# A change to a kernel

A Trainium2 kernel in Tile. Each change is traced through the code before it is run; then its result is given, and at the end why.

## The inputs

From the reference program:

~~~python
D_MODEL = 2048
BATCH = 1
SEQ = 512
DEPTH = 1
D_MIX = D_MODEL
N_MIXERS = 4
MIX_W = D_MIX // N_MIXERS
IN_COLS = 6 * MIX_W
S5_GROUP_CH = 16
S5_GROUPS = MIX_W // S5_GROUP_CH
S5_STATE = 64
CONV_WIDTH = 31
LRU_HEADS = 8
LRU_HEAD_DIM = MIX_W // LRU_HEADS
LRU_CONV_WIDTH = 4
LRU_C = 8.0
POOL_WINDOWS = (2, 4, 8, 16)
POOL_GROUP_W = MIX_W // len(POOL_WINDOWS)
FFN_DIM = 5504
FFN_CONV_WIDTH = 3
EPS = 1e-6
kernel_name = "hybrid_parallel_s5_conformer_rglru_pool"
_first_inputs = setup_inputs
_narrow_inputs = setup_inputs
~~~

The reference program's inputs, by name, type and shape:

~~~text
x: float32 [1, 512, 2048]
norm_mix_g: float32 [1, 2048]
w_in: float32 [1, 2048, 3072]
s5_lam_re: float32 [1, 32, 64]
s5_lam_im: float32 [1, 32, 64]
s5_log_step: float32 [1, 32]
s5_b_re: float32 [1, 32, 64, 16]
s5_b_im: float32 [1, 32, 64, 16]
s5_c_re: float32 [1, 32, 16, 64]
s5_c_im: float32 [1, 32, 16, 64]
s5_d: float32 [1, 512]
s5_w_glu: float32 [1, 512, 512]
s5_b_glu: float32 [1, 512]
cv_w_dw: float32 [1, 31, 512]
cv_b_dw: float32 [1, 512]
cv_ln_g: float32 [1, 512]
cv_ln_b: float32 [1, 512]
cv_w_pw: float32 [1, 512, 512]
cv_b_pw: float32 [1, 512]
lru_w_conv: float32 [1, 4, 512]
lru_b_conv: float32 [1, 512]
lru_w_r: float32 [1, 8, 64, 64]
lru_b_r: float32 [1, 512]
lru_w_i: float32 [1, 8, 64, 64]
lru_b_i: float32 [1, 512]
lru_lam: float32 [1, 512]
pool_w: float32 [1, 4, 128, 128]
pool_scale: float32 [1, 512]
w_out: float32 [1, 2048, 2048]
norm_ffn_g: float32 [1, 2048]
ffn_w_up: float32 [1, 2048, 11008]
ffn_w_dw: float32 [1, 3, 5504]
ffn_b_dw: float32 [1, 5504]
ffn_w_down: float32 [1, 5504, 2048]
norm_final_g: float32 [2048]
~~~

## The kernel

This version passes the check below.

~~~python
import numpy as np
import concourse.bacc as _bacc
import concourse.bass as bass
import concourse.tile as tile
from concourse import mybir
from concourse.bass_utils import run_bass_kernel_spmd as _run
F32 = mybir.dt.float32
F32R = mybir.dt.float32r
I32 = mybir.dt.int32
AF = mybir.ActivationFunctionType
ALU = mybir.AluOpType
ADD, SUB, MUL = ALU.add, ALU.subtract, ALU.mult
P = 128
D = 2048
S = 512
KT = D // P
MW = 512
FFN = 5504
NF = FFN // P
EPS = 1e-6
CW = 31
PACK = [
    ("g_ffn", 16), ("g_fin", 16), ("mask", 2),
    ("s5_d", 4), ("s5_b_glu", 4), ("cv_w", 4 * CW), ("cv_b", 4), ("ln_g", 4), ("ln_b", 4),
    ("b_pw", 4), ("lru_w", 16), ("lru_b", 4), ("lru_br", 4), ("lru_bi", 4), ("lru_lam", 4),
    ("pool_s", 4), ("f_w", 3 * NF), ("f_b", NF), ("rc", 16), ("eye", 128),
]
OFF = {}
_o = 0
for _n, _w in PACK:
    OFF[_n] = (_o, _w)
    _o += _w
NPACK = _o
NS = 272
MAGIC = 12582912.0
HALF1 = 22
class Kernel:
    def __init__(self, tc, a, out):
        self.tc, self.nc, self.a, self.out = tc, tc.nc, a, out
        self.gens = []
    def prm(self, name, i=0, n=1):
        o, _ = OFF[name]
        return self.par[:, o + i:o + i + n]
    def tt(self, out, x, y, op, eng=None):
        (eng or self.nc.vector).tensor_tensor(out, x, y, op=op)
    def stt(self, out, x, s, y, op0, op1):
        self.nc.vector.scalar_tensor_tensor(out, x, s, y, op0=op0, op1=op1)
    def ts(self, out, x, s0, s1, op0, op1=None, eng=None):
        eng = eng or self.nc.vector
        if op1 is None:
            eng.tensor_scalar(out, x, s0, None, op0=op0)
        else:
            eng.tensor_scalar(out, x, s0, s1, op0=op0, op1=op1)
    def act(self, out, x, f, scale=1.0, bias=0.0):
        self.nc.scalar.activation(out, x, f, scale=scale, bias=bias)
    def tmp(self, tag, w=512, dt=F32, pool=None):
        self.nt += 1
        return (pool or self.tp).tile([P, w], dt, tag=tag, name=f"{tag}_{self.nt}")
    def at(self, i, dt=F32R):
        self.nt += 1
        return self.ap.tile([P, S], dt, tag=f"A{i}", name=f"A{i}_{self.nt}")
    def mt(self, i, dt=F32):
        self.nt += 1
        return self.mp.tile([P, S], dt, tag=f"M{i}", name=f"M{i}_{self.nt}")
    def pa(self, w=512):
        self.nt += 1
        return self.psA.tile([P, w], F32, tag="a", name=f"pa{self.nt}")
    def pb(self, w=512):
        self.nt += 1
        return self.psB.tile([P, w], F32, tag="b", name=f"pb{self.nt}")
    def mm(self, ps, l, r, start, stop):
        self.nc.tensor.matmul(ps, lhsT=l, rhs=r, start=start, stop=stop)
    def mm3(self, ps, lh, ll, rh, rl, start, stop):
        self.mm(ps, lh, rh, start, False)
        self.mm(ps, lh, rl, False, False)
        self.mm(ps, ll, rh, False, stop)
    def split_to(self, hi, lo, src, scale=None):
        if scale is None:
            self.nc.scalar.copy(hi, src)
            self.tt(lo, src, hi.bitcast(F32), SUB)
        else:
            self.act(hi, src, AF.Copy, scale=scale)
            self.stt(lo, src, scale, hi.bitcast(F32), MUL, SUB)
    def split(self, src, tag):
        hi, lo = self.tmp(tag + "h", dt=F32R), self.tmp(tag + "l", dt=F32R)
        self.split_to(hi, lo, src)
        return hi, lo
    def plan(self, srcs):
        self.srcs, self.staged, self.used = srcs, {}, 0
    def stage_upto(self, n):
        n = min(n, len(self.srcs))
        while len(self.staged) < n:
            i = len(self.staged)
            with self.tc.high_priority(self.hp):
                raw = self.wp.tile([P, 1024], F32, tag="raw", name=f"raw{i}")
                src = self.srcs[i]
                dst = raw if src.ndim == 2 else raw.rearrange("p (k c)->p k c", k=src.shape[1])
                hi = self.wp.tile([P, 1024], F32R, tag="hi", name=f"hi{i}")
                lo = self.wp.tile([P, 1024], F32R, tag="lo", name=f"lo{i}")
                if i == 0:
                    for k in range(2):
                        c = slice(512 * k, 512 * k + 512)
                        self.nc.sync.dma_start(raw[:, c], src[:, k])
                        self.split_to(hi[:, c], lo[:, c], raw[:, c])
                else:
                    self.nc.sync.dma_start(dst, src)
                    self.split_to(hi, lo, raw)
            self.staged[i] = (hi, lo)
    def chunk(self):
        self.stage_upto(self.used + 2)
        c = self.staged[self.used]
        self.used += 1
        return c
    def add(self, gen, weight):
        self.gens.append((gen, weight))
    def pump(self, budget):
        idle = 0
        while budget > 0 and self.gens and idle < len(self.gens):
            g, w = self.gens.pop(0)
            self.gens.append((g, w))
            try:
                for n in range(w):
                    cost = next(g)
                    if cost is None:
                        idle += 1
                        break
                    idle = 0
                    budget -= cost
            except StopIteration:
                self.gens.pop()
                idle = 0
    def finish(self, gen):
        self.gens = [(g, w) for g, w in self.gens if g is not gen]
        for _ in gen:
            pass
    def rstd_bc(self, acc, n, dst):
        nc = self.nc
        ps = self.pb()
        for t in range(4):
            self.mm(ps[:, t:t + 1], acc[:, t * P:(t + 1) * P], self.ones[:, 0:1], True, True)
        r = self.tmp("tiny", 16, pool=self.cp)
        v, s, y, w = r[:, 0:4], r[:, 4:8], r[:, 8:12], r[:, 12:16]
        self.ts(v, ps[:, 0:4], 1.0 / n, EPS, MUL, ADD)
        self.act(s, v, AF.Sqrt)
        nc.vector.reciprocal(y, s)
        self.tt(w, y, y, MUL)
        self.tt(w, w, v, MUL)
        self.ts(w, w, -0.5, 1.5, MUL, ADD)
        self.tt(y, y, w, MUL)
        ps2 = self.pb()
        for t in range(4):
            self.mm(ps2[:, t * P:(t + 1) * P], y[:, t:t + 1].broadcast_to([P, P]), self.prm("eye", 0, 128), True, True)
        nc.scalar.copy(dst, ps2)
    def exp_acc(self, out, x, k, r, t, d, ki):
        self.ts(k, x, 1.4426950408889634, MAGIC, MUL, ADD)
        yield 400
        self.ts(k, k, MAGIC, None, SUB)
        self.stt(r, k, -0.693359375, x, MUL, ADD)
        yield 800
        self.stt(r, k, 2.12194440e-4, r, MUL, ADD)
        self.act(t, r, AF.Tanh, scale=0.5)
        self.ts(d, t, -1.0, 1.0, MUL, ADD)
        yield 800
        self.nc.vector.reciprocal(d, d)
        yield 1900
        self.stt(out, t, 1.0, d, ADD, MUL)
        self.ts(k, k, 127.0, 0.0, ADD, ALU.max)
        yield 800
        self.ts(k, k, 255.0, 8388608.0, ALU.min, MUL)
        self.nc.vector.tensor_copy(ki, k)
        yield 800
        self.tt(out, out, ki.bitcast(F32), MUL)
        yield 400
    def s5_prep(self):
        nc, a = self.nc, self.a
        V = nc.vector
        with self.tc.tile_pool(name="prep", bufs=1) as pp:
            cnt = [0]
            def T(w=NS, dt=F32):
                cnt[0] += 1
                return pp.tile([P, w], dt, name=f"pr{cnt[0]}")
            self.BB = [self.mt(12 + e).rearrange("p (r c)->p r c", r=2) for e in range(2)]
            self.CC = [self.mt(14 + e).rearrange("p (r c)->p r c", r=2) for e in range(2)]
            lam = pp.tile([P, 3, NS], F32, name="lamp")
            nc.sync.dma_start(lam, a["s5_lam"])
            bch = pp.tile([P, 2, 256], F32, name="bch")
            nc.sync.dma_start(bch, a["s5_bch"])
            bst = pp.tile([P, 2, 256], F32, name="bst")
            nc.sync.dma_start(bst, a["s5_bst"])
            cst = pp.tile([P, 2, 256], F32, name="cst")
            nc.sync.dma_start(cst, a["s5_cst"])
            lr, li, ls = lam[:, 0], lam[:, 1], lam[:, 2]
            k, r, t, d, st = T(), T(), T(), T(), T()
            ki = T(dt=I32)
            yield from self.exp_acc(st, ls, k, r, t, d, ki)
            ar, th = T(), T()
            self.tt(ar, lr, st, MUL)
            self.tt(th, li, st, MUL)
            yield 1200
            self.ts(k, th, 0.15915494309189535, MAGIC, MUL, ADD)
            self.ts(k, k, MAGIC, None, SUB)
            yield 800
            self.stt(th, k, -6.28125, th, MUL, ADD)
            self.stt(th, k, -1.9350051879882812e-3, th, MUL, ADD)
            yield 800
            self.stt(th, k, -3.0199159819e-7, th, MUL, ADD)
            self.ts(th, th, -3.1415925, 3.1415925, ALU.max, ALU.min)
            yield 800
            sn, sh = T(), T()
            self.act(sn, th, AF.Sin)
            self.act(sh, th, AF.Sin, scale=0.5)
            em, ea, q2 = T(), T(), T()
            self.act(t, ar, AF.Tanh, scale=0.5)
            self.ts(d, t, -1.0, 1.0, MUL, ADD)
            yield 400
            V.reciprocal(d, d)
            yield 1900
            self.stt(em, t, 2.0, d, MUL, MUL)
            self.ts(ea, em, 1.0, None, ADD)
            yield 800
            self.stt(q2, sh, 2.0, sh, MUL, MUL)
            cb = T()
            self.ts(cb, q2, -1.0, 1.0, MUL, ADD)
            yield 800
            br, bi, zr = T(), T(), T()
            self.tt(br, ea, cb, MUL)
            self.tt(bi, ea, sn, MUL)
            yield 800
            self.tt(zr, em, cb, MUL)
            self.tt(zr, zr, q2, SUB)
            yield 800
            den, cr, ci, w = T(), T(), T(), T()
            self.tt(den, lr, lr, MUL)
            self.tt(w, li, li, MUL)
            self.tt(den, den, w, ADD)
            yield 1200
            V.reciprocal(den, den)
            yield 1900
            self.tt(cr, zr, lr, MUL)
            self.tt(w, bi, li, MUL)
            self.tt(cr, cr, w, ADD)
            yield 1200
            self.tt(cr, cr, den, MUL)
            self.tt(ci, bi, lr, MUL)
            self.tt(w, zr, li, MUL)
            yield 1200
            self.tt(ci, ci, w, SUB)
            self.tt(ci, ci, den, MUL)
            yield 800
            pr, pi = br[:, 0:16], bi[:, 0:16]
            w1, w2 = T(16), T(16)
            for lev in range(8):
                nr, nni, ni = self.PW[:, lev, 0], self.PW[:, lev, 1], self.PW[:, lev, 2]
                self.tt(w1, pr, pr, MUL)
                self.tt(w2, pi, pi, MUL)
                self.tt(nr, w1, w2, SUB)
                self.stt(ni, pr, 2.0, pi, MUL, MUL)
                self.stt(nni, pr, -2.0, pi, MUL, MUL)
                pr, pi = nr, ni
                yield 600
            def cmul(o_r, o_i, xr, xi, yr, yi, wa):
                self.tt(o_r, xr, yr, MUL, nc.gpsimd)
                self.tt(wa, xi, yi, MUL, nc.gpsimd)
                self.tt(o_r, o_r, wa, SUB, nc.gpsimd)
                self.tt(o_i, xr, yi, MUL, nc.gpsimd)
                self.tt(wa, xi, yr, MUL, nc.gpsimd)
                self.tt(o_i, o_i, wa, ADD, nc.gpsimd)
            wa = T(256)
            BB = self.BB
            cmul(BB[1][:, 0], BB[1][:, 1], cr[:, 16:NS], ci[:, 16:NS], bch[:, 0], bch[:, 1], wa)
            yield 10
            cmul(BB[0][:, 0], BB[0][:, 1], br[:, 16:NS], bi[:, 16:NS], BB[1][:, 0], BB[1][:, 1], wa)
            yield 10
            v3 = lambda x: x.rearrange("p (j h)->p j h", h=16)
            bc = lambda x: x[:, 0:16].unsqueeze(2).broadcast_to([P, 16, 16])
            wb = v3(T(256))
            br2, bi2 = v3(T(256)), v3(T(256))
            cmul(br2, bi2, bc(cr), bc(ci), v3(bst[:, 0]), v3(bst[:, 1]), wb)
            yield 10
            CC = self.CC
            cl, cl2 = v3(CC[0][:, 1]), v3(CC[1][:, 1])
            cmul(v3(CC[0][:, 0]), cl, bc(br), bc(bi), v3(cst[:, 0]), v3(cst[:, 1]), wb)
            cmul(v3(CC[1][:, 0]), cl2, bc(br), bc(bi), v3(CC[0][:, 0]), cl, wb)
            nc.scalar.mul(cl, cl, -1.0)
            nc.scalar.mul(cl2, cl2, -1.0)
            yield 10
            b32 = pp.tile([P, 2, 16, 32], F32, name="b32")
            c32 = pp.tile([P, 2, 2, 16, 32], F32, name="c32")
            nc.gpsimd.memset(b32, 0.0)
            nc.gpsimd.memset(c32, 0.0)
            for gp in range(2):
                h, c = slice(64 * gp, 64 * gp + 64), slice(16 * gp, 16 * gp + 16)
                nc.scalar.copy(b32[h, 0, :, c], br2[h])
                nc.scalar.copy(b32[h, 1, :, c], bi2[h])
                nc.scalar.copy(c32[h, 0, 0, :, c], v3(cst[:, 0])[h])
                nc.scalar.mul(c32[h, 0, 1, :, c], v3(cst[:, 1])[h], -1.0)
                nc.scalar.copy(c32[h, 1, 0, :, c], v3(CC[0][:, 0])[h])
                nc.scalar.copy(c32[h, 1, 1, :, c], cl[h])
            ps = self.pb()
            for m in range(2):
                for j in range(16):
                    q, jj = divmod(j, 4)
                    o = ps[32 * jj:32 * jj + 32, 128 * m + 32 * q:128 * m + 32 * q + 32]
                    self.mm(o, b32[:, 0, j], c32[:, m, 0, j], True, False)
                    self.mm(o, b32[:, 1, j], c32[:, m, 1, j], False, True)
            yield 10
            for jj in range(4):
                rows = slice(32 * jj, 32 * jj + 32)
                for m, t, o in ((0, 0, 0), (1, 0, 64), (0, 1, 64)):
                    c0 = o + 32 * (jj % 2)
                    src = ps[rows, 128 * m:128 * m + 128].rearrange("p (q c)->p q c", q=4)
                    dh, dl = (x[rows, :, t, c0:c0 + 32] for x in (self.Dh, self.Dl))
                    nc.scalar.copy(dh, src)
                    self.tt(dl, src, dh.bitcast(F32), SUB)
                yield 600
    def s5_main(self):
        nc = self.nc
        sp = self.s5p
        for q in range(4):
            u = self.mixed[q]
            uh = sp.tile([P, 2, 256], F32R, tag="uh", name=f"uh{q}")
            ul = sp.tile([P, 2, 256], F32R, tag="ul", name=f"ul{q}")
            u3 = u.rearrange("p (t i)->p t i", t=2)
            nc.scalar.copy(uh, u3)
            self.tt(ul, u3, uh.bitcast(F32), SUB)
            yield 600
            bh = sp.tile([P, 2, 2, 2, 64], F32R, tag="bh", name=f"bh{q}")
            bl = sp.tile([P, 2, 2, 2, 64], F32R, tag="bl", name=f"bl{q}")
            for e in range(2):
                for gp in range(2):
                    m = self.prm("mask", gp)
                    self.ts(bh[:, e, :, gp], self.BB[e][:, :, 64 * q:64 * q + 64], m, None, MUL)
                    self.stt(bl[:, e, :, gp], self.BB[e][:, :, 64 * q:64 * q + 64], m, bh[:, e, :, gp].bitcast(F32), MUL, SUB)
                yield 800
            X = sp.tile([P, 4, 2, 257], F32, tag="X", name=f"X{q}")
            nc.gpsimd.memset(X[:, :, :, 0:1], 0.0)
            for jj in range(4):
                rows = slice(32 * jj, 32 * jj + 32)
                ps = self.pb().rearrange("p (r i)->p r i", r=2)
                for ri in range(2):
                    for e in range(2):
                        l_h, l_l = bh[rows, e, ri], bl[rows, e, ri]
                        self.mm3(ps[:, ri], l_h, l_l, uh[rows, e], ul[rows, e], e == 0, e == 1)
                nc.scalar.copy(X[:, jj, :, 1:257], ps)
                yield 10
            for lev, dd, up in [(l, 1 << l, True) for l in range(8)] + [(l, 1 << l, False) for l in range(6, -1, -1)]:
                if up:
                    tgt, srcs = slice(2 * dd, 257, 2 * dd), slice(dd, 257 - dd, 2 * dd)
                    n = 128 // dd
                else:
                    tgt, srcs = slice(3 * dd, 257, 2 * dd), slice(2 * dd, 257 - dd, 2 * dd)
                    n = 128 // dd - 1
                if n >= 100:
                    for jj in range(4):
                        j = 4 * q + jj
                        Tg, Y = X[:, jj, :, tgt], X[:, jj, :, srcs]
                        w = lambda c: self.PW[:, lev, c, j:j + 1]
                        self.stt(Tg, Y, w(0), Tg, MUL, ADD)
                        self.stt(Tg[:, 0], Y[:, 1], w(1), Tg[:, 0], MUL, ADD)
                        self.stt(Tg[:, 1], Y[:, 0], w(2), Tg[:, 1], MUL, ADD)
                        yield 950
                else:
                    Tg, Y = X[:, :, :, tgt], X[:, :, :, srcs]
                    js = slice(4 * q, 4 * q + 4)
                    l1 = self.PW[:, lev, 0, js].unsqueeze(2).unsqueeze(3).broadcast_to([P, 4, 2, n])
                    l2 = self.PW[:, lev, 1:3, js].rearrange("p t j->p j t").unsqueeze(3).broadcast_to([P, 4, 2, n])
                    w1 = self.tmp("bk1")[:, 0:8 * n].rearrange("p (j t n)->p j t n", j=4, t=2)
                    w2 = self.tmp("bk2")[:, 0:8 * n].rearrange("p (j t n)->p j t n", j=4, t=2)
                    self.tt(w1, Y, l1, MUL)
                    self.tt(w2, Y[:, :, ::-1, :], l2, MUL)
                    self.tt(Tg, Tg, w1, ADD)
                    self.tt(Tg, Tg, w2, ADD)
                    yield 4 * (100 + 8.3 * n)
            cp = self.Cpad
            for e in range(2):
                for gp in range(2):
                    hs = slice(64 * gp, 64 * gp + 64)
                    for par in range(2):
                        c0 = 64 * e + 32 * par + 16 * gp
                        s = self.CC[e][hs].rearrange("p r (q w t h)->p r q w t h", q=4, w=2, t=2)[:, :, q, :, par, :]
                        dh = cp[hs, 0].rearrange("p r (w t) c->p r w t c", t=2)[:, :, :, par, c0:c0 + 16]
                        dl = cp[hs, 1].rearrange("p r (w t) c->p r w t c", t=2)[:, :, :, par, c0:c0 + 16]
                        nc.gpsimd.tensor_copy(dh, s)
                        self.tt(dl, s, dh.bitcast(F32), SUB, nc.gpsimd)
            yield 10
            yq = self.tmp("bk1")
            for pair in range(2):
                ps = self.pb(256)
                r64 = slice(64 * pair, 64 * pair + 64)
                for t in range(2):
                    self.mm3(ps, self.Dh[r64, q, t], self.Dl[r64, q, t], uh[r64, t], ul[r64, t], t == 0, False)
                for par in range(2):
                    jj = 2 * pair + par
                    xh = sp.tile([P, 2, 256], F32R, tag="xh", name=f"xh{q}_{jj}")
                    xl = sp.tile([P, 2, 256], F32R, tag="xl", name=f"xl{q}_{jj}")
                    nc.scalar.copy(xh, X[:, jj, :, 0:256])
                    self.tt(xl, X[:, jj, :, 0:256], xh.bitcast(F32), SUB)
                    yield 610
                    for ri in range(2):
                        self.mm3(ps, cp[:, 0, ri, jj], cp[:, 1, ri, jj], xh[:, ri], xl[:, ri], False, par == 1 and ri == 1)
                yp = sp.tile([P, 256], F32, tag="yp", name=f"yp{q}_{pair}")
                nc.scalar.copy(yp, ps)
                for e in range(2):
                    nc.gpsimd.dma_start(yq[r64, 256 * e:256 * e + 256], yp[64 * e:64 * e + 64])
                yield 10
            y = self.tmp("bk2")
            self.stt(y.rearrange("p (i t)->p t i", t=2), u3, self.prm("s5_d", q), yq.rearrange("p (t i)->p t i", t=2), MUL, ADD)
            yield 663
            self.act(u, y, AF.Gelu_apprx_tanh)
            yield 10
        self.s5_done = True
    def square(self, ins):
        ps = [self.pb() for _ in range(4)]
        for k in range(4):
            if k % 2 == 0:
                wh, wl = self.chunk()
            xh, xl = ins(k)
            for o in range(4):
                c = slice((k % 2) * 512 + o * P, (k % 2) * 512 + o * P + P)
                self.mm3(ps[o], wh[:, c], wl[:, c], xh, xl, k == 0, k == 3)
        return ps
    def cv_in(self, c, pv, pg):
        hv, gg = self.tmp("cva"), self.tmp("cva")
        self.stt(hv, pv, 0.5, self.rstd, MUL, MUL)
        self.tt(gg, pg, self.rstd, MUL)
        self.act(gg, gg, AF.Tanh, scale=0.5)
        h = self.tmp("h")
        self.stt(h, gg, 1.0, hv, ADD, MUL)
        return (h,)
    def dwconv(self, acc, x, taps, name, c, bias):
        w = lambda d: self.prm(name, c * taps + taps - 1 - d)
        self.act(acc, x, AF.Identity, scale=w(0), bias=self.prm(bias, c))
        yield 10
        for d in range(1, taps):
            self.stt(acc[:, d:], x[:, 0:S - d], w(d), acc[:, d:], MUL, ADD)
            yield 663
    def cv_conv(self, c, h):
        acc = self.mt(4 + c)
        self.mixed[4 + c] = acc
        yield from self.dwconv(acc, h, CW, "cv_w", c, "cv_b")
    def cv_norm(self):
        nc = self.nc
        accs = self.mixed[4:8]
        s1 = self.tmp("cvb")
        self.tt(s1, accs[0], accs[1], ADD)
        for c in (2, 3):
            self.tt(s1, s1, accs[c], ADD)
            yield 600
        mu = self.pb()
        self.mm(mu, self.inv, s1, True, True)
        for c in range(4):
            self.tt(accs[c], accs[c], mu, SUB)
            yield 600
        s2 = self.tmp("cvb")
        nc.scalar.square(s2, accs[0])
        for c in range(1, 4):
            sq = self.tmp("cvc")
            nc.scalar.square(sq, accs[c])
            self.tt(s2, s2, sq, ADD)
            yield 600
        rs = self.tmp("cvb")
        self.rstd_bc(s2, MW, rs)
        yield 1000
        for c in range(4):
            t = self.tmp("cvc")
            self.tt(accs[c], accs[c], rs, MUL)
            g, b = self.half[:, 4 + c:5 + c], self.half[:, 8 + c:9 + c]
            self.act(t, accs[c], AF.Tanh, scale=g, bias=b)
            self.act(accs[c], accs[c], AF.Identity, scale=g, bias=b)
            self.stt(accs[c], t, 1.0, accs[c], ADD, MUL)
            yield 1200
    def lru_in(self, c, px, pg):
        x, g = self.tmp("h"), self.mt(8 + c)
        self.tt(x, px, self.rstd, MUL)
        self.tt(g, pg, self.rstd, MUL)
        self.act(g, g, AF.Gelu_apprx_tanh)
        self.mixed[8 + c] = g
        return (x,)
    def lru(self, c, x):
        nc = self.nc
        raw = self.tmp("swr", 256)
        nc.gpsimd.dma_start(raw[:, 0:P], self.a["lru_wr"][:, c])
        nc.gpsimd.dma_start(raw[:, P:], self.a["lru_wi"][:, c])
        wh, wl = self.tmp("swh", 256, F32R), self.tmp("swl", 256, F32R)
        self.split_to(wh, wl, raw)
        yield 300
        xc = self.tmp("l_x")
        yield from self.dwconv(xc, x, 4, "lru_w", c, "lru_b")
        xh, xl = self.split(xc, "lx")
        yield 600
        pr, pi = self.pb(), self.pb()
        self.mm3(pr, wh[:, 0:P], wl[:, 0:P], xh, xl, True, True)
        self.mm3(pi, wh[:, P:], wl[:, P:], xh, xl, True, True)
        r, i, a, z = (self.tmp(t) for t in ("l_r", "l_i", "l_a", "l_z"))
        self.act(r, pr, AF.Tanh, scale=0.5, bias=self.half[:, 12 + c:13 + c])
        self.act(i, pi, AF.Tanh, scale=0.5, bias=self.half[:, 16 + c:17 + c])
        yield 10
        lm, lp2 = self.lc[:, c:c + 1], self.lc[:, 4 + c:5 + c]
        self.act(a, r, AF.Exp, scale=lm, bias=lm)
        self.act(r, r, AF.Tanh, scale=lp2, bias=lp2)
        yield 10
        for _ in range(2):
            self.stt(z, a, 1.0, r, ADD, MUL)
            self.ts(a, z, -1.0, 1.0, MUL, ADD)
            yield 900
        self.act(r, r, AF.Sqrt)
        self.stt(xc, i, 1.0, xc, ADD, MUL)
        yield 600
        self.stt(r, a, 1.0, r, ADD, MUL)
        yield 600
        self.stt(xc, xc, 0.5, r, MUL, MUL)
        yield 600
        nc.vector.tensor_tensor_scan(z, a, xc, 0.0, op0=MUL, op1=ADD)
        yield 600
        g = self.mixed[8 + c]
        self.tt(g, z, g, MUL)
        yield 600
    def pool_in(self, c, px):
        x = self.tmp("h")
        self.tt(x, px, self.rstd, MUL)
        return (x,)
    def pool(self, c, x):
        nc = self.nc
        win = 2 << c
        cur = x
        for l in range(c + 1):
            d = 1 << l
            nx = self.tmp("l_z" if l % 2 else "l_a")
            nc.scalar.copy(nx[:, 0:d], cur[:, 0:d])
            self.tt(nx[:, d:], cur[:, d:], cur[:, 0:S - d], ADD)
            cur = nx
            yield 600
        h = win - 1
        self.tt(cur[:, 0:h], cur[:, 0:h], self.prm("rc", 0, h), MUL)
        self.tt(x[:, 0:h], cur[:, 0:h], x[:, 0:h], SUB)
        self.stt(x[:, h:], cur[:, h:], 1.0 / win, x[:, h:], MUL, SUB)
        self.mixed[12 + c] = x
        yield 800
    def pool_out(self, c, hi, lo):
        raw = self.tmp("swr", 256)
        self.nc.gpsimd.dma_start(raw[:, 0:P], self.a["pool_w"][c])
        wh, wl = self.tmp("swh", 256, F32R), self.tmp("swl", 256, F32R)
        self.split_to(wh[:, 0:P], wl[:, 0:P], raw[:, 0:P])
        xh, xl = self.split(self.mixed[12 + c], "lx")
        ps = self.pb()
        self.mm3(ps, wh[:, 0:P], wl[:, 0:P], xh, xl, True, True)
        self.split_to(hi, lo, ps, self.prm("pool_s", c))
    def consts(self):
        nc, h = self.nc, self.half
        self.ts(h[:, 0:4], self.prm("s5_b_glu", 0, 4), 0.5, None, MUL)
        self.ts(h[:, 4:8], self.prm("ln_g", 0, 4), 0.5, None, MUL)
        self.ts(h[:, 8:12], self.prm("ln_b", 0, 4), 0.5, None, MUL)
        self.ts(h[:, 12:16], self.prm("lru_br", 0, 4), 0.5, None, MUL)
        self.ts(h[:, 16:20], self.prm("lru_bi", 0, 4), 0.5, None, MUL)
        yield 500
        lam = self.prm("lru_lam", 0, 4)
        z = self.tmp("lsc", 48, pool=self.cp)
        v = [z[:, 4 * n:4 * n + 4] for n in range(12)]
        zi = self.tmp("lsi", 4, dt=I32, pool=self.cp)
        x, e, k, r, t, d, s, s2, p, m = v[:10]
        self.ts(m, lam, -1.0, 0.0, MUL, ALU.max)
        self.ts(x, lam, -1.0, None, MUL)
        self.tt(x, x, lam, ALU.min)
        yield 300
        yield from self.exp_acc(e, x, k, r, t, d, zi)
        self.ts(d, e, 2.0, None, ADD)
        nc.vector.reciprocal(d, d)
        self.tt(s, e, d, MUL)
        self.tt(s2, s, s, MUL)
        self.ts(p, s2, 1.0 / 17, 1.0 / 15, MUL, ADD)
        yield 600
        for c in (13, 11, 9, 7, 5, 3, 1):
            self.tt(p, p, s2, MUL)
            self.ts(p, p, 1.0 / c, None, ADD)
            yield 300
        self.tt(p, p, s, MUL)
        self.stt(m, p, 2.0, m, MUL, ADD)
        self.ts(self.lc[:, 0:4], m, -4.0, None, MUL)
        self.ts(self.lc[:, 4:8], m, 2.0, None, MUL)
        yield 500
    def main(self):
        tc, nc, a = self.tc, self.nc, self.a
        self.nt = 0
        self.hp = 2000
        self.bud = 4000
        self.s5_done = False
        with (
            tc.manual_schedule(engines={mybir.EngineType.SP}),
            tc.tile_pool(name="cp", bufs=1) as cp,
            tc.tile_pool(name="ap", bufs=1) as ap,
            tc.tile_pool(name="mp", bufs=1) as mp,
            tc.tile_pool(name="wp", bufs=2) as wp,
            tc.tile_pool(name="psA", bufs=4, space=bass.MemoryType.PSUM) as psA,
            tc.tile_pool(name="psB", bufs=4, space=bass.MemoryType.PSUM) as psB,
        ):
            self.cp, self.ap, self.mp, self.wp, self.psA, self.psB = cp, ap, mp, wp, psA, psB
            srcs = [a["w_a"][:, 2 * i:2 * i + 2] for i in range(8)]
            order = [t for c in range(4) for t in (c, 4 + c)]
            order += [t for c in range(4) for t in (8 + c, 12 + c)]
            order += [16 + c for c in range(4)]
            for t in order:
                srcs += [a["w_b"][t][:, 8 * h:8 * h + 8] for h in range(2)]
            wo = a["w_out"]
            gr1, gr2 = (8, 10, 12, 14), (4, 6, 0, 2)
            for q in range(4):
                srcs += [wo[:, k:k + 2, 512 * q:512 * q + 512] for k in gr1]
            srcs += [a[n][:, 2 * i:2 * i + 2] for n in ("cv_pw", "s5_glu") for i in range(2)]
            for q in range(4):
                srcs += [wo[:, k:k + 2, 512 * q:512 * q + 512] for k in gr2]
            halves = ((0, HALF1), (HALF1, NF))
            for f0, f1 in halves:
                for f in range(f0, f1):
                    for t in (f, NF + f):
                        srcs += [a["w_up"][t][:, 8 * h:8 * h + 8] for h in range(2)]
                for sw in range(2):
                    srcs += [a["w_down"][f * P:f * P + P, 1024 * sw:1024 * sw + 1024] for f in range(f0, f1)]
            self.plan(srcs)
            self.par = cp.tile([P, NPACK], F32, name="par")
            self.ones = cp.tile([P, 1], F32, name="ones")
            nc.vector.memset(self.ones, 1.0)
            self.inv = cp.tile([P, P], F32, name="inv")
            nc.vector.memset(self.inv, 1.0 / MW)
            self.half = cp.tile([P, 20], F32, name="half")
            self.lc = cp.tile([P, 8], F32, name="lc")
            self.rstd = cp.tile([P, S], F32, name="rstd")
            self.mixed = [None] * 16
            with tc.tile_pool(name="s5k", bufs=1) as s5k:
                self.PW = s5k.tile([P, 8, 3, 16], F32, name="PW")
                self.Dh = s5k.tile([P, 4, 2, P], F32R, name="Dh")
                self.Dl = s5k.tile([P, 4, 2, P], F32R, name="Dl")
                nc.gpsimd.memset(self.Dh.bitcast(F32), 0.0)
                nc.gpsimd.memset(self.Dl.bitcast(F32), 0.0)
                self.mixers(s5k)
            self.tail()
    def xload(self, kt):
        nc = self.nc
        with self.tc.high_priority(self.hp):
            x = self.mt(kt)
            nc.sync.dma_start(x, self.a["xT"][:, kt])
            self.hh[kt], self.hl[kt] = self.at(kt), self.at(16 + kt)
            self.split_to(self.hh[kt], self.hl[kt], x, self.gmix[:, kt:kt + 1])
            if kt == 0:
                nc.scalar.square(self.acc, x)
            else:
                q = self.tmp("sq")
                nc.scalar.square(q, x)
                self.tt(self.acc, self.acc, q, ADD, nc.gpsimd)
    def proj_tile(self, budget):
        ps = self.pa()
        for h in range(2):
            wh, wl = self.chunk()
            for k in range(8):
                kt = 8 * h + k
                c = slice(k * P, k * P + P)
                self.mm3(ps, wh[:, c], wl[:, c], self.hh[kt], self.hl[kt], kt == 0, kt == 15)
            if h == 0:
                self.pump(budget)
        return ps
    def mixers(self, s5k):
        tc, nc = self.tc, self.nc
        self.hh, self.hl = [None] * 16, [None] * 16
        with tc.tile_pool(name="tp0", bufs=2) as tp0:
            self.tp = tp0
            self.gmix = tp0.tile([P, 16], F32, name="gmix")
            nc.sync.dma_start(self.gmix, self.a["g_mix"])
            self.acc = self.tmp("acc")
            ps = [self.pa() for _ in range(4)]
            self.stage_upto(1)
            for kt in (0, 1):
                self.xload(kt)
            prep = None
            for i in range(8):
                if i < 7:
                    self.stage_upto(i + 2)
                    for kt in range(4 * i + 2, min(4 * i + 6, 16)):
                        self.xload(kt)
                if i == 3:
                    nc.sync.dma_start(self.par, self.a["par"])
                    prep = self.s5_prep()
                    self.add(prep, 1)
                wh, wl = self.chunk()
                for k, o in [(k, o) for k in range(2) for o in range(4)] if i < 7 else [(k, o) for o in range(4) for k in range(2)]:
                    kt = 2 * i + k
                    c = slice(k * S + o * P, k * S + o * P + P)
                    self.mm3(ps[o], wh[:, c], wl[:, c], self.hh[kt], self.hl[kt], kt == 0, kt == 15)
                if i == 6:
                    self.rstd_bc(self.acc, D, self.rstd)
                self.pump(3500)
            for q in range(4):
                u = self.mt(q)
                self.mixed[q] = u
                v = lambda x: x.rearrange("p (i t)->p t i", t=2)
                self.tt(u.rearrange("p (t i)->p t i", t=2), v(ps[q]), v(self.rstd), MUL)
            self.finish(prep)
        with (
            tc.tile_pool(name="tp", bufs=1) as tp,
            tc.tile_pool(name="tp2", bufs=2) as tp2,
            tc.tile_pool(name="tp4", bufs=4) as tp4,
            tc.tile_pool(name="s5p", bufs=1) as s5p,
        ):
            self.tp, self.s5p = tp, s5p
            many = {"cva": tp2, "cvb": tp2, "cvc": tp2, "h": tp4}
            base_tmp = self.tmp
            self.tmp = lambda tag, w=512, dt=F32, pool=None: base_tmp(tag, w, dt, pool or many.get(tag))
            self.Cpad = s5p.tile([P, 2, 2, 4, P], F32R, name="Cpad")
            nc.gpsimd.memset(self.Cpad.bitcast(F32), 0.0)
            s5, cv, lp = self.s5_main(), self.chain(0), self.chain(1)
            self.add(lp, 3)
            self.add(cv, 3)
            self.add(s5, 2)
            self.add(self.consts(), 1)
            self.inbox, self.done = [[], []], [0, 0]
            for n in range(12):
                c = n % 4
                fin, run = ((self.cv_in, self.cv_conv), (self.lru_in, self.lru), (self.pool_in, self.pool))[n // 4]
                ps = [self.proj_tile(self.bud) for _ in range(2 if n < 8 else 1)]
                self.until(n - 3)
                self.inbox[n >= 4].append((run, (c,) + fin(c, *ps)))
            self.until(12)
            self.out_proj(s5, cv)
            self.tmp = base_tmp
    def until(self, n):
        while self.done[0] < min(n, 4) or self.done[1] < n - 4:
            self.pump(500)
    def chain(self, i):
        while self.done[i] < (4, 8)[i]:
            if self.done[i] >= len(self.inbox[i]):
                yield None
                continue
            f, args = self.inbox[i][self.done[i]]
            yield from f(*args)
            self.done[i] += 1
        if i == 0:
            yield from self.cv_norm()
    def out_proj(self, s5, cv):
        tc, nc, a = self.tc, self.nc, self.a
        mh, ml = [None] * 16, [None] * 16
        for c in range(4):
            mh[8 + c], ml[8 + c] = self.at(c), self.at(4 + c)
            self.split_to(mh[8 + c], ml[8 + c], self.mixed[8 + c])
        self.x2 = [self.at(16 + d, F32) for d in range(16)]
        for d in range(16):
            nc.gpsimd.dma_start(self.x2[d], a["xT"][:, d])
        for c in range(4):
            mh[12 + c], ml[12 + c] = self.at(8 + c), self.at(12 + c)
            self.pool_out(c, mh[12 + c], ml[12 + c])
        def quad(q, order, budget):
            ps = [self.pa() for _ in range(4)]
            for n, k0 in enumerate(order):
                wh, wl = self.chunk()
                for k, o in [(k, o) for k in range(2) for o in range(4)] if n < 3 else [(k, o) for o in range(4) for k in range(2)]:
                    c = slice(k * S + o * P, k * S + o * P + P)
                    self.mm3(ps[o], wh[:, c], wl[:, c], mh[k0 + k], ml[k0 + k], n == 0 and k == 0, n == 3 and k == 1)
                self.pump(budget)
            return ps
        for q in range(4):
            ps = quad(q, (8, 10, 12, 14), self.bud)
            for o in range(4):
                self.tt(self.x2[4 * q + o], self.x2[4 * q + o], ps[o], ADD)
        self.finish(cv)
        def sin(base):
            def f(k):
                h, l = self.tmp("l_r" if k % 2 else "l_a", dt=F32R), self.tmp("l_i" if k % 2 else "l_z", dt=F32R)
                self.split_to(h, l, self.mixed[base + k])
                return h, l
            return f
        ps = self.square(sin(4))
        for c in range(4):
            self.act(self.mixed[4 + c], ps[c], AF.Identity, bias=self.prm("b_pw", c))
        self.finish(s5)
        ps = self.square(sin(0))
        for o in range(4):
            t = self.tmp("cva")
            self.act(t, ps[o], AF.Tanh, scale=0.5, bias=self.half[:, o:o + 1])
            self.stt(self.mixed[o], t, 1.0, self.mixed[o], ADD, MUL)
        for n, k in enumerate((4, 5, 6, 7, 0, 1, 2, 3)):
            mh[k], ml[k] = self.at(2 * n), self.at(2 * n + 1)
            self.split_to(mh[k], ml[k], self.mixed[k], 0.5 if k < 4 else None)
        self.quad = quad
    def tail(self):
        tc, nc, a = self.tc, self.nc, self.a
        self.gens = []
        with tc.tile_pool(name="bp", bufs=1) as bp, tc.tile_pool(name="fp", bufs=2) as fp:
            self.tp = fp
            h2, l2 = [], []
            acc = fp.tile([P, S], F32, tag="acc", name="acc2")
            for q in range(4):
                ps = self.quad(q, (4, 6, 0, 2), 0)
                for o in range(4):
                    d = 4 * q + o
                    x = self.x2[d]
                    self.tt(x, x, ps[o], ADD)
                    h2.append(bp.tile([P, S], F32R, name=f"h2_{d}"))
                    l2.append(bp.tile([P, S], F32R, name=f"l2_{d}"))
                    self.split_to(h2[d], l2[d], x, self.prm("g_ffn", d))
                    self.sumsq(acc, x, d == 0)
            rstd = self.cp.tile([P, S], F32, name="rstd2")
            self.rstd_bc(acc, D, rstd)
            acc = fp.tile([P, S], F32, tag="acc", name="acc3")
            for f0, f1 in ((0, HALF1), (HALF1, NF)):
                acts = []
                for f in range(f0, f1):
                    pp = []
                    for t in range(2):
                        ps = self.pa() if t == 0 else self.pb()
                        pp.append(ps)
                        for h in range(2):
                            wh, wl = self.chunk()
                            for k in range(8):
                                kt = 8 * h + k
                                c = slice(k * P, k * P + P)
                                self.mm3(ps, wh[:, c], wl[:, c], h2[kt], l2[kt], kt == 0, kt == 15)
                    n = f - f0
                    act = self.at(n, F32) if n < 16 else self.mt(n - 16)
                    g, c = self.mt(6 + f % 2), self.mt(8 + f % 2)
                    self.tt(g, pp[0], rstd, MUL)
                    self.act(c, g, AF.Identity, scale=self.prm("f_w", 3 * f + 2), bias=self.prm("f_b", f))
                    for d in (1, 2):
                        self.stt(c[:, d:], g[:, 0:S - d], self.prm("f_w", 3 * f + 2 - d), c[:, d:], MUL, ADD)
                    self.act(c, c, AF.Gelu_apprx_tanh)
                    self.tt(act, pp[1], rstd, MUL)
                    self.tt(act, act, c, MUL)
                    acts.append(act)
                for sw in range(2):
                    ps = [self.pa() if d < 4 else self.pb() for d in range(8)]
                    for n, f in enumerate(range(f0, f1)):
                        wh, wl = self.chunk()
                        ah, al = self.mt(10 + n % 3, F32R), self.mt(13 + n % 3, F32R)
                        self.split_to(ah, al, acts[n])
                        for d in range(8):
                            c = slice(d * P, d * P + P)
                            self.mm3(ps[d], wh[:, c], wl[:, c], ah, al, n == 0, f == f1 - 1)
                    for d in range(8):
                        x = self.x2[8 * sw + d]
                        self.tt(x, x, ps[d], ADD)
                        if f1 == NF:
                            self.sumsq(acc, x, sw == 0 and d == 0)
            self.rstd_bc(acc, D, rstd)
            for d in range(16):
                x = self.x2[d]
                self.stt(x, x, self.prm("g_fin", d), rstd, MUL, MUL)
                nc.sync.dma_start(self.out[:, d], x)
    def sumsq(self, acc, x, first):
        if first:
            self.nc.scalar.square(acc, x)
        else:
            q = self.tmp("sq")
            self.nc.scalar.square(q, x)
            self.tt(acc, acc, q, ADD)
def kernel(x, norm_mix_g, w_in, s5_lam_re, s5_lam_im, s5_log_step, s5_b_re, s5_b_im,
           s5_c_re, s5_c_im, s5_d, s5_w_glu, s5_b_glu, cv_w_dw, cv_b_dw, cv_ln_g, cv_ln_b,
           cv_w_pw, cv_b_pw, lru_w_conv, lru_b_conv, lru_w_r, lru_b_r, lru_w_i, lru_b_i,
           lru_lam, pool_w, pool_scale, w_out, norm_ffn_g, ffn_w_up, ffn_w_dw, ffn_b_dw,
           ffn_w_down, norm_final_g):
    f = lambda v: np.asarray(v)
    C = np.ascontiguousarray
    col = lambda v: f(v).reshape(-1, P).T
    taps = lambda v: f(v).reshape(f(v).shape[0], -1, P).transpose(2, 1, 0).reshape(P, -1)
    ch = np.arange(P)
    vals = {
        "g_ffn": col(norm_ffn_g[0]), "g_fin": col(norm_final_g),
        "mask": np.stack([(ch // 16) % 2 == 0, (ch // 16) % 2 == 1], 1),
        "s5_d": col(s5_d[0]), "s5_b_glu": col(s5_b_glu[0]), "cv_w": taps(cv_w_dw[0]), "cv_b": col(cv_b_dw[0]),
        "ln_g": col(cv_ln_g[0]), "ln_b": col(cv_ln_b[0]), "b_pw": col(cv_b_pw[0]),
        "lru_w": taps(lru_w_conv[0]), "lru_b": col(lru_b_conv[0]), "lru_br": col(lru_b_r[0]),
        "lru_bi": col(lru_b_i[0]), "lru_lam": col(lru_lam[0]), "pool_s": col(pool_scale[0]),
        "f_w": taps(ffn_w_dw[0]), "f_b": col(ffn_b_dw[0]),
        "rc": np.broadcast_to(1.0 / (np.arange(16) + 1.0), (P, 16)), "eye": np.eye(P),
    }
    par = C(np.concatenate([vals[n].astype(np.float32) for n, _ in PACK], 1))
    kt = lambda w: f(w).reshape(-1, P, f(w).shape[-1]).transpose(1, 0, 2)
    st = lambda v: f(v).reshape(16, P).T
    chl = lambda v: np.repeat(f(v).reshape(4, 8, 1, 64), 16, 2).reshape(4, P, 64).transpose(1, 0, 2).reshape(P, 256)
    ls = np.broadcast_to(f(s5_log_step[0])[:, None], (32, 64))
    s5_lam = C(np.stack([np.concatenate([st(v), chl(v)], 1) for v in (s5_lam_re[0], s5_lam_im[0], ls)], 1))
    bch = lambda v: f(v).reshape(4, 8, 64, 16).transpose(1, 3, 0, 2).reshape(P, 256)
    bst = lambda v: f(v).reshape(16, P, 16).transpose(1, 0, 2).reshape(P, 256)
    cst = lambda v: f(v).transpose(0, 2, 1).reshape(16, P, 16).transpose(1, 0, 2).reshape(P, 256)
    two = lambda g, x0, x1: C(np.stack([g(x0[0]), g(x1[0])], 1))
    def diag(w):
        o = np.zeros((P, 4, P), np.float32)
        for h in range(8):
            r = slice(64 * (h % 2), 64 * (h % 2) + 64)
            o[r, h // 2, r] = f(w)[h]
        return o
    tiles = lambda w: C(f(w).reshape(KT, P, -1, P).transpose(2, 1, 0, 3))
    ins = {
        "par": par, "g_mix": C(col(norm_mix_g[0])), "xT": C(kt(f(x)[0].T)), "w_a": C(kt(f(w_in)[0, :, :MW])), "w_b": tiles(f(w_in)[0, :, MW:]),
        "s5_lam": s5_lam, "s5_bch": two(bch, s5_b_re, s5_b_im), "s5_bst": two(bst, s5_b_re, s5_b_im),
        "s5_cst": two(cst, s5_c_re, s5_c_im), "s5_glu": C(kt(s5_w_glu[0])), "cv_pw": C(kt(cv_w_pw[0])),
        "lru_wr": diag(lru_w_r[0]), "lru_wi": diag(lru_w_i[0]), "pool_w": C(f(pool_w)[0]),
        "w_out": C(kt(w_out[0])), "w_up": tiles(ffn_w_up[0]), "w_down": C(f(ffn_w_down)[0]),
    }
    nc = _bacc.Bacc("TRN2", target_bir_lowering=False, num_devices=1)
    aps = {n: nc.dram_tensor(n, v.shape, F32, kind="ExternalInput").ap() for n, v in ins.items()}
    out = nc.dram_tensor("out", (P, KT, S), F32, kind="ExternalOutput").ap()
    with tile.TileContext(nc) as tc:
        Kernel(tc, aps, out).main()
    r = _run(nc, [ins], core_ids=[0])
    y = np.asarray(r.results[0]["out"])
    return C(y.transpose(1, 0, 2).reshape(D, S).T).reshape(1, S, D)
~~~

## The check

Each version is built for the chip and then run in the instruction-level simulator with its race detector on. The run must end, and the outputs must be finite and agree with the reference within bounds. A version can fail by a data race, a semaphore race, a deadlock, NaN or inf, wrong values, a read of memory that it has not written, or a refusal by the build. The simulator fills memory that was never written with NaN and refuses most reads of bytes that still belong to an earlier tile. Tile gives a tile its slot at its first write; tiles of one tag take their slots in the order in which the code first writes them, while other ready work may be reordered; a deadlock over slots is found when the kernel is built.

## Change 1, to the kernel above

~~~diff
--- before.py
+++ after.py
@@ -674,7 +674,7 @@
                     self.stage_upto(i + 2)
                     for kt in range(4 * i + 2, min(4 * i + 6, 16)):
                         self.xload(kt)
-                if i == 3:
+                if i == 2:
                     nc.sync.dma_start(self.par, self.a["par"])
                     prep = self.s5_prep()
                     self.add(prep, 1)
@@ -683,14 +683,16 @@
                     kt = 2 * i + k
                     c = slice(k * S + o * P, k * S + o * P + P)
                     self.mm3(ps[o], wh[:, c], wl[:, c], self.hh[kt], self.hl[kt], kt == 0, kt == 15)
-                if i == 6:
-                    self.rstd_bc(self.acc, D, self.rstd)
+                if i == 5:
+                    with tc.high_priority(self.hp):
+                        self.rstd_bc(self.acc, D, self.rstd)
                 self.pump(3500)
             for q in range(4):
                 u = self.mt(q)
                 self.mixed[q] = u
                 v = lambda x: x.rearrange("p (i t)->p t i", t=2)
                 self.tt(u.rearrange("p (t i)->p t i", t=2), v(ps[q]), v(self.rstd), MUL)
+            first = self.proj_tile(self.bud)
             self.finish(prep)
         with (
             tc.tile_pool(name="tp", bufs=1) as tp,
@@ -708,12 +710,16 @@
             self.add(lp, 3)
             self.add(cv, 3)
             self.add(s5, 2)
-            self.add(self.consts(), 1)
+            cst = self.consts()
+            self.add(cst, 1)
             self.inbox, self.done = [[], []], [0, 0]
             for n in range(12):
                 c = n % 4
+                if n == 3:
+                    self.finish(cst)
                 fin, run = ((self.cv_in, self.cv_conv), (self.lru_in, self.lru), (self.pool_in, self.pool))[n // 4]
-                ps = [self.proj_tile(self.bud) for _ in range(2 if n < 8 else 1)]
+                ps = [first] if n == 0 else []
+                ps += [self.proj_tile(self.bud) for _ in range((2 if n < 8 else 1) - len(ps))]
                 self.until(n - 3)
                 self.inbox[n >= 4].append((run, (c,) + fin(c, *ps)))
             self.until(12)
~~~

### Trace

1. The diff, hunk by hunk.
   - `if i == 3` becomes `if i == 2`: the `par` DMA and the creation of `s5_prep` move up one trip. They touch `par`, the `prep` pool, and tags M12 to M15 through `BB` and `CC`.
   - `rstd_bc` moves from i == 6 to i == 5, under `tc.high_priority(self.hp)`. It touches `acc`, the `tiny` tile, two psB tiles, `par`'s `eye` and `rstd`.
   - `first = self.proj_tile(self.bud)` is placed after the four `u` multiplies and before `self.finish(prep)`, inside `tp0`. It touches one psA tile, two weight chunks and one pump.
   - `cst = self.consts()` gets a name and is finished at n == 3. It touches `half`, `lc`, `lsc` and `lsi`.
   - At n == 0 the list `ps` starts from `first`, and one more tile is projected.

2. M tags under the earlier start. `xload` runs `range(4 * i + 2, min(4 * i + 6, 16))`: i=0 gives kt 2..5, i=1 gives 6..9, i=2 gives 10..13, i=3 gives 14 and 15, and later trips give none. Previously all sixteen x tiles were traced before the first prep pump. Now the pump that ends i=2 runs `self.CC = [self.mt(14 + e)...]`, so the `tile()` calls for CC on M14 and M15 precede those of x14 and x15. The pool has `bufs=1`. Can CC hold the slot and lock out x14, which the i=7 matmuls need?

3. A slot is given at the first write, so the first write of CC has to be located. It is the `cmul(v3(CC[0][:, 0]), cl, ...)` call. Prep yields before it: `exp_acc` gives 400+800+800+1900+800+800+400 = 5900, the arithmetic up to `ci` gives 15400, and the eight power levels give 4800, so about 26100. The pump of i=2 has budget 3500 and stops after 400+800+800+1900 = 3900, inside `exp_acc`. The x14 and x15 DMAs are traced at the top of i=3, so on M14 and M15 the x tile is written first and CC second. CC then waits for the split and square of x14, neither of which depends on CC. BB on M12 and M13 follows x12 and x13, which were already traced at i=2. That question is answered by the budget count.

4. SP order, which `manual_schedule` fixes as written. At i=2 the order is raw3, x10..x13, `par`, then `lam`, `bch`, `bst`, `cst` from the first step of prep; at i=3 it is raw4, x14, x15. Could a prep load stall the x loads in a ring? The prep tiles are fresh single tiles, and `par` is a fresh tile of `cp`, so those DMAs wait for no release. raw4 waits for the split of raw2, which needs the hi and lo slots of chunk 0, released by the matmuls of i=0. Those matmuls need only x0 and x1, loaded earlier. No ring forms.

5. Pool nesting. `prep` now opens before the tags A14, A15, A30 and A31 are first asked for. Does an outer pool tolerate a new tag while an inner pool is open? In the printed kernel `rstd_bc` asks `cp` for `tiny` while `prep` is open, and `tp` receives its tags after `s5p` has opened. The outer pools therefore already grow under open inner ones, and their totals are unchanged: the same tags, the same nesting, no new size. `prep` still closes inside `tp0`, either in a pump or in `finish(prep)`.

6. `rstd_bc` at i == 5. Its inputs are `acc`, complete once x15's `self.tt(self.acc, self.acc, q, ADD, nc.gpsimd)` is traced at i=3, and `eye`, from the `par` DMA traced at i=2. Both writers precede the reads in the trace, so Tile records the read-after-write edges, and raised priority cannot overtake a dependency. `ones` is memset before `mixers`.

7. psB slots for it. `ps` and `ps2` are the first two b tiles; prep's `ps = self.pb()` lies beyond 26100, while only the pumps of i=2, 3 and 4 precede, roughly 11000 to 12000. The first-write order is `ps`, `ps2`, then the tile of prep, with four slots. Raised priority changes only when the PE meets the small matmuls. Their wait is on `acc`, whose chain of x DMA, square and add needs no main matmul: the M and `sq` slots recycle through splits, squares and adds alone. The main matmuls behind them can thus be delayed but not blocked for ever.

8. `first` and psA. The four `ps` tiles fill four slots. `first` takes the slot of `ps[0]` after `self.tt(u..., v(ps[q]), v(self.rstd), MUL)` has read it. That multiply needs `rstd`, whose matmuls are earlier and independent of `first`, and M0 to M3, which x0 to x3 release after split and square. Does the matmul of `first` overwrite an unread sum? The release depends on every accessor, so its write waits.

9. Chunks. The trips use 0..7, so `first` uses chunks 8 and 9, which are the two halves of `order[0]` = 0. At n=0 the loop count is 2 − 1 = 1 and takes chunks 10 and 11, tile 4 = `pg`. `cv_in(c, pv, pg)` gets them in that order. For n=1, `ps = []` and two tiles are made; for n=8..11 one each. The chunk order matches `srcs`.

10. The pump inside `first` meets only `prep` in `self.gens`. If prep ends there, `self.gens.pop()` removes it, and `finish(prep)` then loops over an exhausted generator and does nothing. `hh` and `hl` remain the mixer splits until `out_proj`, so `first` reads the right operands. Closing `tp0` touches neither, since `first` lives in psA.

11. `consts`. At n=3 `finish(cst)` drains what remains, or nothing. It runs outside any `pump`, so replacing `self.gens` is safe. Its readers come later: `lru` enters its inbox at n=4, `cv_norm` after four convolutions, `out_proj` at the end. `lsc` and `lsi` are allocated once. The local name `cst` in `mixers` is distinct from the tile in `s5_prep`.

12. `s5_main` reads `BB`, `CC`, `PW`, `Dh` and `Dl`, and is created after `finish(prep)`, so all writers are traced first. No operand changes engine or memory, and no arithmetic changes.

13. Weighing. The riskiest new access is CC on M14 and M15, requested before x14 and x15; the `self.pump(3500)` budget against 26100 of prep cost closes it, because the x tiles are written first. The remaining doubt is builder treatment of a tile requested early on a single-slot tag. The forecast is a pass.

Verdict before the run: it passes the check (chance of passing: 86 in 100).

### Result

The version passed the check.

## Why change 1 passed

A near version read memory that it had not written, or went out of bounds:

~~~text
RuntimeError: Attempt to read data for sbuf tensor lc_81 (id: 10) accessed memory that's uninitialized
~~~

From that version to this one:

~~~diff
--- before.py
+++ after.py
@@ -711,8 +711,11 @@
             self.add(cv, 3)
             self.add(s5, 2)
-            self.add(self.consts(), 1)
+            cst = self.consts()
+            self.add(cst, 1)
             self.inbox, self.done = [[], []], [0, 0]
             for n in range(12):
                 c = n % 4
+                if n == 3:
+                    self.finish(cst)
                 fin, run = ((self.cv_in, self.cv_conv), (self.lru_in, self.lru), (self.pool_in, self.pool))[n // 4]
                 ps = [first] if n == 0 else []
~~~

Tile takes its dependencies from the order in which the code traces instructions, so a reader of `lc` traced before its writer gets no edge to wait for it. The only writers are the two `self.ts(self.lc...` lines at the end of `consts`, after 17 yields with one yield per turn in `pump`. The reader is `lru`, through `lm, lp2`.

In the kernel before the change nothing but pump turns kept that order: both projections of n == 0 pumped after `consts` was added, so 10 such pumps ran by the first `lru` append at n == 4. Moving one projection into `first` spends its pump while only `prep` is queued, which leaves 9.

The near version has that loss without the drain, and the message reports uninitialized data in `lc_81`. The message does not name the reading instruction; likely it is `self.act(a, r, AF.Exp, scale=lm, bias=lm)`, the first use of `lc`. The exact turn was not recounted.

Here `self.finish(cst)` at n == 3 traces every remaining write of `half` and `lc` before n == 4 puts any `lru` in the inbox and before `cv_norm` can start. The rule comes from the code and the tracing order; the message confirms it.

On a chip. No chip run of this version is shown, and a pass in the simulator leaves that open.

The trace in hindsight. The forecast was right. Step 11 decided it: `finish(cst)` drains the generator at n=3, while "`lru` enters its inbox at n=4". It treated the drain as harmless and did not count the pump that `first` takes from `consts`, so it never saw that the line is needed. One claim is false, without effect on the result: step 7 says that the chain of `acc` "needs no main matmul". The x14 and x15 DMAs follow raw4 in the fixed SP order, and by step 4 raw4 waits for the matmuls of i=0. Those matmuls do not need `acc`, so nothing is blocked for ever. The counts hold: 5900, 15400, 4800 and 26100 recount as stated, the i=2 pump spends 3900, and the next two bring 11800, within step 7's range. Step 13 called CC on M14 and M15 the riskiest access; the near version's message points at `lc` instead. Its open doubt, a tile requested early on a single-slot tag, is settled for this build and simulator only.

To carry over. When a change moves a call that pumps generators ahead of the point where a generator is added, check that the generator's writes are still traced before their first reader, by an explicit drain and not by remaining turns.
